# A change to a kernel

A Trainium2 kernel in raw Bass. Each change is traced through the code before it is run; then its result is given, and at the end why.

## The inputs

From the reference program:

~~~python
D_MODEL = 1024
BATCH = 1
SEQ = 256
DEPTH = 1
CHUNK = 64
HEAD_DIM = 64
N_BRANCH = 4
BRANCH_WIDTH = D_MODEL // N_BRANCH
CONV_WIDTH = 3
SC_WIDTH = BRANCH_WIDTH
SB_HEADS = BRANCH_WIDTH // HEAD_DIM
SB_WIDTH = SB_HEADS * HEAD_DIM
SB_BLOCK = 128
RW_HEADS = BRANCH_WIDTH // HEAD_DIM
RW_WIDTH = RW_HEADS * HEAD_DIM
RW_DECAY_LORA = 64
RW_A_LORA = 64
RW_GATE_LORA = 128
RW_GN_EPS = 64e-5
RW_DECAY_SCALE = math.exp(-0.5)
SG_GROUPS = 4
SG_WIDTH = BRANCH_WIDTH
SG_GROUP_WIDTH = SG_WIDTH // SG_GROUPS
SG_CHUNK = 128
D_FF = ((8 * D_MODEL // 3 + 127) // 128) * 128
RMS_EPS = 1e-6
LN_EPS = 1e-5
SC_OFF = 0
SB_OFF = SC_OFF + 3 * SC_WIDTH
RW_OFF = SB_OFF + 3 * SB_WIDTH
RW_COLS = 3 * RW_WIDTH + RW_DECAY_LORA + RW_A_LORA + RW_GATE_LORA
SG_OFF = RW_OFF + RW_COLS
GATE_OFF = SG_OFF + 2 * SG_WIDTH
IN_COLS = GATE_OFF + N_BRANCH * D_MODEL
DEPTH_2 = 2
N_A = DEPTH_2 // 2
N_B = DEPTH_2 - N_A
MIX_WIDTH = D_MODEL
MEM_LEN = 256
MEM_HEADS = 4
SWA_KV_HEADS = 4
EPS = 1e-6
def setup_inputs(seed=0):
    out = dict(first_inputs(seed))
    for name, value in second_inputs(seed + 1).items():
        if name != "x":
            out[name + "_2"] = value
    return out
def setup_inputs(seed=0):
    import zlib
    import numpy as np
    out = dict(_drawn_inputs(seed))
    spreads = {}
    factors = {'gate_b': 3.319,
     'rw_w2': 3.731,
     'rw_a0': 6.818,
     'rw_k_k': 8.0,
     'rw_k_a': 6.116,
     'rw_gn_g': 6.726,
     'rw_gn_b': 8.0,
     'sg_ln_g': 8.0,
     'sg_ln_b': 29.939,
     'sg_b': 5.686,
     'norm_mix_2': 4.231,
     'pool_scale_2': 4.195,
     'kv_norm_2': 8.0,
     'k_norm_2': 21.74,
     'q_norm_2': 22.258,
     'mem_norm_2': 8.0,
     'mem_q_norm_2': 8.0,
     'mem_k_norm_2': 8.0,
     'sinks_2': 64.0,
     'norm_mlp_2': 5.162}
    for name, (base, spread) in spreads.items():
        noise = np.random.default_rng([zlib.crc32(name.encode()), seed]).standard_normal(out[name].shape)
        drawn = base * np.exp(spread * noise) if base else spread * noise
        out[name] = jnp.asarray(drawn.astype(out[name].dtype))
    for name, factor in factors.items():
        out[name] = (out[name] * factor).astype(out[name].dtype)
    return out
~~~

## The kernel

This version passes the check below. Parts that the changes do not touch are left out, as marked.

~~~python
import math
from contextlib import ExitStack
import numpy as np
import concourse.bass as bass
from concourse import mybir
F32 = mybir.dt.float32
F32R = mybir.dt.float32r
BF16 = mybir.dt.bfloat16
ALU = mybir.AluOpType
ACT = mybir.ActivationFunctionType
AX_X = mybir.AxisListType.X
P = 128
T = 256
D = 1024
KT = D // P
BW = 256
DFF1 = ((8 * D // 3 + 127) // 128) * 128
FT1 = DFF1 // P
DFF2 = 4 * D
# ... lines 20 to 26 left out
PG, PGW = 4, 192
LN2 = math.log(2.0)
HEAD_AT = (0, 3, 1, 4, 2, 5, 6, 9, 7, 10, 8, 11)
SLOPE_AT = [2.0 ** (-8.0 * (h + 1) / QH) for h in HEAD_AT]
# ... lines 31 to 36 left out
PAN = {}
# ... lines 38 to 42 left out
_PCOLS = [("mix_g", 8), ("gate_b", 32), ("sc_w", 6), ("mu", 8), ("w0", 2), ("a0", 2), ("k_k", 2),
          ("k_a", 2), ("r_k", 2), ("gn_g", 2), ("gn_b", 2), ("ln_g", 2), ("ln_b", 2), ("ffn_g", 8),
          ("conv", 6 * FT1), ("fin_g", 8), ("mix2_g", 16), ("pool_s", 6), ("kv_g", 8), ("k_g", 1),
# ... lines 46 to 53 left out
_CCOLS = [("ident", 128), ("ones", 128), ("bones", 128), ("eps", 8), ("suffix", 128), ("strict", 128),
          ("incl", 128), ("dist", 384), ("count", 128)]
# ... lines 56 to 65 left out
def shape_constants():
    c = np.zeros((P, NCC), np.float32)
    r = np.arange(P)
    def put(name, a):
        c[:, CC[name]:CC[name] + a.shape[1]] = a
    put("ident", np.eye(P))
    put("ones", np.ones((P, P)))
    put("bones", (r[:, None] // 64 == r[None, :] // 64) * 1.0)
    put("suffix", (r[:, None] >= r[None, :]) * 1.0)
    put("strict", (r[:, None] < r[None, :]) * 1.0)
    put("incl", (r[:, None] <= r[None, :]) * 1.0)
    key = np.arange(2 * P)[None, :]
    own = r[:, None] - r[None, :]
    both = r[:, None] + P - key
# ... lines 80 to 89 stand in the diff
    lv = np.zeros((P, len(JOINS), B64), np.float32)
    row, col = r[:, None] % B64, np.arange(B64)[None, :]
    for i, join in enumerate(JOINS):
        for b in join:
            lv[:, i] += (row // (2 * b) == col // (2 * b)) & (row % (2 * b) < b) & (col % (2 * b) >= b)
    return c, lv
def build(nc, A):
    ctx = ExitStack()
    sems = {}
    def S(name):
        if name not in sems:
            sems[name] = ctx.enter_context(nc.semaphore(name))
        return sems[name]
    base = 16512
    top = [base]
    def place(name, shape, dt=F32, at=None):
        size = int(np.prod(shape[1:])) * (2 if dt == BF16 else 4)
# ... lines 107 to 120 left out
    xh = place("xh", [P, KT, T], F32R)
    xl = place("xl", [P, KT, T], F32R)
# ... lines 123 to 184 left out
    mh = place("mh", [P, KT, T], F32R)
    ml = place("ml", [P, KT, T], F32R)
# ... lines 187 to 198 left out
    poolw = place("poolw", [P, PG, 2, PGW])
# ... lines 200 to 220 left out
    zp = place("zp", [P, 6, T + 16])
    s2 = place("s2", [P, 6, T + 16])
    s4 = place("s4", [P, 6, T + 16])
# ... lines 224 to 230 left out
    wk2 = place("wk2", [P, KT, T], at=max(top[0], h_end["zp"]))
# ... lines 232 to 236 left out
    DB = [nc.alloc_psum_tensor(f"D{i}", [P, 2, T], F32) for i in range(4)]
# ... lines 238 to 244 left out
    POOL_PARTS = [((0, 0, 128), (1, 0, 64)), ((1, 64, 128), (2, 0, 128)),
                  ((3, 0, 128), (4, 0, 64)), ((4, 64, 128), (5, 0, 128))]
    def c(name, lo=0, n=P, rows=slice(0, P)):
        return cst[rows, CC[name] + lo:CC[name] + lo + n]
    def eps(i):
        return cst[:, CC["eps"] + i:CC["eps"] + i + 1]
    def pcol(name, i=0, rows=slice(0, P)):
        return par[rows, PC[name] + i:PC[name] + i + 1]
# ... lines 253 to 280 left out
    W = [("norm", 0)] + [("panel", PAN["rw"] + i) for i in range(4)]
    W += [("rw_low",), ("panel", PAN["sc"]), ("rw_gates",), ("panel", PAN["sc"] + 1), ("rw_cum",), ("rw_square",),
          ("panel", PAN["sc"] + 2), ("panel", PAN["sg"]), ("rw_key",), ("panel", PAN["sg"] + 1), ("rw_scale",), ("rw_mix",),
          ("panel", PAN["sb"]), ("sg_gelu",), ("panel", PAN["sb"] + 1), ("rw_turn",),
          ("panel", PAN["sb"] + 2), ("sg_mean",), ("sc",), ("ahead_lo", PAN["sb"] + 2)]
# ... lines 286 to 294 left out
    for b in range(4):
        fill += [("panel", PAN[f"gate{b}"] + i) for i in range(4)] + ([("panel", PAN[f"out{b}"])] if b < 3 else [])
    slots = []
    for f in fill:
        if WHAT[f[1]][0] not in OUTS:
            slots.append(("begin", f[1]))
        slots.append(f)
    held = [i for i in range(len(slots)) if i + 1 < len(slots) and WHAT[slots[i + 1][1]][0] in OUTS]
    put = {i: [] for i in range(len(slots))}
    put[0].append(("sg_var",))
    put[2] += sbs.pop(0)
    put[3] += sbs.pop(0)
    room = [i for i in range(4, slots.index(("panel", PAN["out2"]))) if i not in held]
    for k, steps in enumerate(sbs):
        put[room[k * len(room) // len(sbs)]] += steps
# ... lines 310 to 313 left out
    for k, steps in enumerate(joined):
        put[room[k]] += steps
    for i, f in enumerate(slots):
        W.append(f)
        W += put[i]
        if WHAT[f[1]][0] in OUTS:
            W.append(("ahead_lo", f[1]))
    W += [("panel", PAN["out3"]), ("merge_split",)]
    sums = {n: [("add_sq", n, i) for i in (1, 2, 3)[:3 if n > 1 else 2]] for n in range(1, 7)}
    wo, mkv = PAN["wo"], PAN["mkv0"]
    W += [("mem_load",), ("panel", wo), ("part", 1, 0), ("panel", wo + 1), ("mem_squares",), ("part", 1, 1), ("add_mem",)]
    W += [("panel", wo + 2), ("part", 1, 2)] + sums[1]
    W += [("begin", wo + 3), ("mem_sum",), ("panel", wo + 3), ("part", 1, 3), ("ahead_lo", wo + 3)]
    W += [("ffn", 0), ("squares", 2)] + sums[2]
    W += [("ahead", mkv), ("begin", mkv), ("root", 2), ("final_norm",), ("panel", mkv), ("parts", 3)]
    m0, q1, k1, q2 = PAN["in0m"], PAN["in1"], PAN["kv"], PAN["in1b"]
    o0, o1 = PAN["wout0"], PAN["wout1"]
    W += [("panel", mkv + 1), ("hn_square", 0)] + sums[3]
# ... lines 332 to 339 stand in the diff
    W += [("ffn", 1), ("parts", 5)] + sums[5]
    W += [("panel", PAN["mkv1"]), ("hn_square", 1), ("panel", PAN["mkv1"] + 1), ("root", 5), ("parts5b",),
          ("panel", q1), ("turn_mv", 1), ("hn", 1), ("square_m", 1), ("ahead", q1 + 1), ("begin", q1 + 1), ("sum_m", 1),
          ("panel", q1 + 1), ("square_s", 0), ("ahead", k1), ("begin", k1), ("score_m", 1), ("sum_s", 0), ("root_s", 0), ("panel", k1),
          ("hn_square", 2), ("begin", k1 + 1), ("exp_m", 1), ("soft_m", 1), ("hn", 2), ("ahead", k1 + 1), ("panel", k1 + 1),
          ("begin", q2), ("ahead", q2), ("turn_p", 1), ("panel", q2), ("square_s", 1), ("turn_v",), ("score_s", 0),
          ("begin", q2 + 1), ("ahead", q2 + 1), ("sum_s", 1), ("pv_m", 1), ("exp_s", 0), ("root_s", 1), ("panel", q2 + 1),
          ("soft_s", 0), ("out_m", 1), ("square_s", 2), ("score_s", 1), ("turn_s", 0), ("sum_s", 2), ("pv_s", 0), ("out_s", 0)]
    W += [("begin", o1), ("root_s", 2), ("exp_s", 1), ("score_s", 2), ("soft_s", 1), ("ahead", o1), ("panel", o1),
          ("ahead", o1 + 1), ("begin", o1 + 1), ("exp_s", 2), ("turn_s", 1), ("panel", o1 + 1), ("pv_s", 1), ("soft_s", 2), ("out_s", 1), ("turn_s", 2),
          ("pv_s", 2), ("out_s", 2), ("ahead", o1 + 2), ("begin", o1 + 2), ("panel", o1 + 2), ("part", 6, 0),
          ("begin", o1 + 3), ("part", 6, 1), ("ahead_hi", o1 + 3), sums[6][0], ("panel", o1 + 3), ("part", 6, 2), ("part", 6, 3),
          sums[6][1], sums[6][2], ("ahead_lo", o1 + 3)]
    W += [("ffn", 2), ("store",)]
# ... lines 354 to 356 left out
    FF = [(NI1, 2, PAN["ffn"], 1), (NI2, 1, PAN["ffn0"], 3), (NI2, 1, PAN["ffn1"], 5)]
# ... lines 358 to 367 left out
    use = 0
    for step in W:
        if step[0] == "panel":
# ... lines 371 to 378 left out
    def projected(eng, name, i):
        sem, count = gread[PAN[name] + i]
        eng.wait_ge(S(sem), count)
    def walk(eng, handlers):
        for step in W:
# ... lines 384 to 410 left out
    def _(sp):
# ... lines 412 to 415 left out
        def run(lo, hi, skip):
            n = (hi - lo) // SLOTS
            with sp.Fori(0, n) as it:
                for u in range(SLOTS):
                    load(Pan(lo + u, it, SLOTS), A["wall"][bass.ds(it * SLOTS + (lo + u - skip), 1), :, :]
                         .rearrange("a p n -> p (a n)"))
            for p in range(lo + n * SLOTS, hi):
# ... lines 423 to 439 left out
        own = Own(pool, "pool_own")
        tt = nc.gpsimd.tensor_tensor
# ... lines 442 to 480 left out
    def _(pe):
        mm = nc.tensor.matmul
        ident, ones, bones = c("ident"), c("ones"), c("bones")
        used = {"g": 0}
        freed = {}
        read_by_dve = [0]
        def free(bank):
            if bank in freed:
                pe.wait_ge(S(freed[bank][0]), freed[bank][1])
        def tile3(out, pan, q, width, hi, lo, start, stop, skip=False):
# ... lines 491 to 496 left out
        def tiles_of(out, pan, w, a_h, a_l, lo=0, hi=4):
# ... lines 498 to 500 left out
        def first_panel(out, pan, count, a_h, a_l):
            order = {XLN["ffn0"]: PAIRS["wout0"], XLN["ffn1"]: PAIRS["wout1"]}.get(count, (0, 1, 2, 3))
            for at, i in enumerate(order):
                pe.wait_ge(S("xl"), count - 3 + at)
# ... lines 505 to 544 left out
        def begin(p):
# ... lines 546 to 548 left out
        def panel(p, upto=4):
            name, i = WHAT[p]
            pan = Pan(p)
            if p in begun:
                lo, args = begun[p]
# ... lines 554 to 614 left out
        def out_pair(name, i, pan, halves=(0, 1)):
            order = PAIRS[name]
            banks = ("G0", "G1", "M0", "M1")
            for half in halves:
                if i < 3:
                    pe.wait_ge(S("xl"), XLN[name] - 3 + i + (half if i == 2 else 0))
# ... lines 621 to 814 left out
        def sb_q(h):
# ... lines 816 to 821 left out
            mm(flat(d1)[:, 256:384], c("suffix"), l3[:, 256:384], skip_group_check=True).then_inc(S("sb_qp"), 1)
        def sb_o(h):
# ... lines 824 to 827 left out
            mm(out[:, 128:256], sbv[:, 1, h * 64:(h + 1) * 64], l3[:, 256:384], start=False, stop=True,
               skip_group_check=True).then_inc(S("sb_op"), 1)
        def ffn(f):
            ni, nu, p0, r0 = FF[f]
# ... lines 832 to 848 left out
            def down_last(i, pan, js):
                pe.wait_ge(S("w_hi"), pan.p + 1)
                for q in range(2):
                    pe.wait_ge(S(f"hid{f}"), nu * i + q + 1)
                    for n in range(8):
                        w_h = whi[:, pan.slot, (2 * n + q) * P:(2 * n + q + 1) * P]
                        for part in (hh, hl):
                            mm(DB[n // 2][:, n % 2, :], w_h, part[:, js % 3, q, :], start=False, stop=False,
                               skip_group_check=True)
                pe.wait_ge(S("w_lo"), pan.p + 1)
                for n in range(8):
                    for q in range(2):
                        w_l = wlo[:, pan.slot, (2 * n + q) * P:(2 * n + q + 1) * P]
                        ins = mm(DB[n // 2][:, n % 2, :], w_l, hh[:, js % 3, q, :], start=False, stop=q == 1,
                                 skip_group_check=True)
# ... lines 864 to 885 left out
            for i in range(4):
                freed[f"D{i}"] = ("x_ready", 4 * FRES[f] + i + 1)
            n = ni * nu
            for b in banks:
                freed[b] = (f"up_read{f}", n)
        def mem_sum():
            free("M0")
            summed(M[0][:, 0, :], mwk, "mem_sum", 0).then_inc(S("mem_st"), 1)
            freed["M0"] = ("mem_rs_read", 1)
        def hn(i):
# ... lines 896 to 899 left out
            freed[bank] = ("hn_read", i + 1)
        two = cst[:, CC["bones"]:CC["bones"] + 65:64]
# ... lines 902 to 906 left out
        def sum_m(l):
# ... lines 908 to 910 left out
            freed["M0"] = ("q_add", 2 * l + 2)
        def sum_s(g):
# ... lines 913 to 915 left out
            freed["M0"] = ("q_add", 5 + g)
        def turn(src, need, sem, bank):
# ... lines 918 to 920 left out
            for s_ in range(2):
                for j in range(2):
                    ins = nc.tensor.transpose(b[:, s_, j * P:(j + 1) * P], src[:, j, s_ * P:(s_ + 1) * P], ident)
            ins.then_inc(S(sem), 1)
        def turn_mv(l):
            turn(mv, (f"mkv{l}", 1), "mv_t", "M0")
            freed["M0"] = ("mvn", l + 1)
        def turn_v():
            turn(vs, ("kv", 1), "vs_t", "M0")
            freed["M0"] = ("vsn", 1)
        def score_m(l):
            pe.wait_ge(S("hn"), l + 1)
            projected(pe, *(("in0q", 0), ("in1", 0))[l])
            for h in range(4):
                j, o = h // 2, 64 * (h % 2)
                free(f"D{h}")
# ... lines 937 to 939 left out
                freed[f"D{h}"] = ("sm_exp", 8 * l + 2 * h + 2)
        def turn_p(l):
            pm, dgm = ((pm0, dgm0), (pm1, dgm1))[l]
            for h in range(4):
                bank, out = f"D{h}", DB[h]
# ... lines 945 to 950 left out
                ins.then_inc(S("turned"), 1)
                freed[bank] = ("copied", 4 * l + h + 1)
        def pv_m(l):
            ptm = (ptm0, ptm1)[l]
            free(f"M{l}")
            pe.wait_ge(S("mvn"), l + 1)
            pe.wait_ge(S("copied"), 4 * l + 4)
            for h in range(4):
                j, o = h // 2, 64 * (h % 2)
                for mt in range(2):
                    ins = mm(M[l][o:o + 64, j, :], mvn[:, mt, h * 64:(h + 1) * 64], ptm[:, h, mt, :],
                             start=mt == 0, stop=mt == 1)
# ... lines 963 to 984 stand in the diff
            for p in range(4 * g, 4 * g + 4):
                b = p % 4
                free(f"D{b}")
                j, o = p // 2, 64 * (p % 2)
                f_ = flat(DB[b])
                mm(f_[:, 0:P], qs[o:o + 64, j, 0:P], ks[o:o + 64, j // 3, 0:P])
                mm(f_[:, P:3 * P], qs[o:o + 64, j, P:T], ks[o:o + 64, j // 3, :]).then_inc(S("scored"), 1)
                freed[f"D{b}"] = ("ws_read", p + 1)
        def turn_s(g):
            for p in range(4 * g, 4 * g + 4):
# ... lines 995 to 1001 left out
                ins.then_inc(S("turned"), 1)
                freed[bank] = ("copied", p + 9)
        def pv_s(g):
# ... lines 1005 to 1018 left out
            freed[bank] = ("xl", 30 + g)
        walk(pe, {"begin": begin, "quarter": quarter, "norm": norm_stat, "root": norm_stat, "panel": panel,
# ... lines 1021 to 1027 left out
                  "turn_v": turn_v, "score_m": score_m, "turn_p": turn_p, "pv_m": pv_m, "pool_mm": pool_mm,
# ... lines 1029 to 1034 left out
    def _(act):
        fn = nc.scalar.activation
        own = Own(act, "act_own")
        def signal(ins, name):
            ins.then_inc(S(name), 1)
        table = [None]
        def tables(name):
            if table[0] != name:
                nc.scalar.preload_act_table_set(name)
                table[0] = name
# ... lines 1045 to 1051 left out
        def split(pan):
# ... lines 1053 to 1056 left out
            signal(fn(whi[:, pan.slot, 0:w], raw[:, pan.slot, 0:w], ACT.Copy), "w_hi")
# ... lines 1058 to 1064 left out
        def square(n, i):
# ... lines 1066 to 1070 left out
            if i == 0:
# ... lines 1072 to 1076 left out
                if n == 4:
                    act.wait_ge(S("pool_d"), 3)
# ... lines 1079 to 1089 left out
        def high(n):
            a, b, pan, _ = NORMS[n]
            reach(act, "pe_panel", pan)
            if b:
                act.wait_ge(S("xl"), b)
# ... lines 1095 to 1105 left out
        def parts(n):
            _, b, pan, (gain, g0) = NORMS[n]
            act.wait_ge(S("xl"), b)
# ... lines 1109 to 1120 left out
        def part(n, i):
            _, b, _, (gain, g0) = NORMS[n]
            act.wait_ge(S("xl"), b)
# ... lines 1124 to 1133 left out
        def ahead(p):
# ... lines 1135 to 1140 left out
        def panel(p):
# ... lines 1142 to 1308 left out
        def ffn(f):
# ... lines 1310 to 1315 left out
            def up(j, pans, js):
                for u, pan in enumerate(pans):
                    if nu == 2:
# ... lines 1319 to 1334 left out
                        signal(fn(sgm[:, u, :], cv[:, u, 0, :], ACT.Tanh, scale=0.5), "silu_e")
# ... lines 1336 to 1356 left out
            def late(i):
                if i == LATE[f][1]:
                    act.wait_ge(S("mem_n"), f + 1)
                    act.wait_ge(S("pe_panel"), PAN[("wo", "wout0")[f]] + 4)
                    for h in range(2):
                        signal(fn(mh[:, 4 * h:4 * h + 4, :], mwk[:, 4 * h:4 * h + 4, :], ACT.Copy), "mem_h")
            def more(pan, ahead):
                q = Pan(pan.p0 + ahead)
                if isinstance(pan.p, int):
                    split_to(pan.p + ahead + 1)
                else:
                    q.p = pan.p + ahead
                    q.turn = pan.turn + (pan.p0 + ahead) // SLOTS - pan.p0 // SLOTS
# ... lines 1370 to 1372 left out
        def mem_load():
# ... lines 1374 to 1376 left out
            act.dma_start(poolw[:], A["pool_w"]).then_inc(S("ld_lora_pool"), 16)
# ... lines 1378 to 1381 left out
        def rows(p):
# ... lines 1383 to 1386 left out
            signal(fn(dst, G[gbank[p]][:, :, :], ACT.Copy), "g_act")
# ... lines 1388 to 1402 left out
        def row_root(k, lo, n):
            act.wait_ge(S("q_add"), (2, 4, 5, 6, 7)[k])
            own(ln(qy[:, lo:lo + n], qa[:, lo:lo + n]))
            signal(fn(qy[:, lo:lo + n], qy[:, lo:lo + n], ACT.Exp, scale=-0.5), "q_y")
# ... lines 1407 to 1410 left out
        def hn(i):
# ... lines 1412 to 1414 left out
            own(ln(hy[:], BANK[HEAD_SUM[i]][:, :, :], bias=eps(EPS6), scale=1.0 / 64))
            signal(fn(hy[:], hy[:], ACT.Exp, scale=-0.5), "hn_y")
        def turn_mv(l):
            act.wait_ge(S("mv_t"), l + 1)
            signal(fn(mvn[:], M[0][:, :, :], ACT.Copy), "mvn")
        def turn_v():
            act.wait_ge(S("vs_t"), 1)
            signal(fn(vsn[:], M[0][:, :, :], ACT.Copy), "vsn")
        def exp_m(l):
            for h in range(4):
                act.wait_ge(S("sm_max"), 4 * l + h + 1)
                for tt in range(2):
                    a = 2 * h + tt
                    signal(fn((pm0, pm1)[l][:, a, :], DB[h][:, tt, :], ACT.Exp, bias=hmax[:, 1, a:a + 1],
                              scale=qt[:, 4 * tt + h:4 * tt + h + 1], accum_out=hmax[:, 2, a:a + 1]), "sm_exp")
        def turn_p(l):
            for h in range(4):
                act.wait_ge(S("turned"), 4 * l + h + 1)
                signal(fn((ptm0, ptm1)[l][:, h, :, :], DB[h][:, :, :], ACT.Copy), "copied")
        def out_m(l):
            act.wait_ge(S("summed"), l + 1)
# ... lines 1436 to 1448 stand in the diff
            own(fn(wmax[:, 0, a], wmax[:, 0, a], ACT.Exp))
            for p in range(4 * g, 4 * g + 4):
                for b, (lo, hi) in enumerate(((0, P), (P, 3 * P))):
                    a = 8 * g + 4 * b + p % 4
                    ins = fn(ss[:, p, lo:hi], ss[:, p, lo:hi], ACT.Exp, bias=wmax[:, 1, a:a + 1],
                             scale=SLOPE_AT[p], accum_out=wmax[:, 2, a:a + 1])
            signal(ins, "ws_exp")
        def turn_s(g):
            for p in range(4 * g, 4 * g + 4):
                act.wait_ge(S("turned"), p + 9)
# ... lines 1459 to 1462 left out
                signal(fn(pt[:, p % 8, :], flat(BANK[TURNED[g > 0][p % 4]])[:, 0:3 * P], ACT.Copy), "copied")
        def out_s(g):
            act.wait_ge(S("summed"), g + 3)
            act.wait_ge(S("pe_panel"), PAN["kv"] + 2)
            signal(fn(mh[:, 2 * g:2 * g + 2, :], BANK[SUMMED[g]][:, :, :], ACT.Copy), "xh")
        walk(act, {"norm": norm, "squares": squares, "root": root, "parts": parts, "parts5b": parts5b, "panel": panel,
# ... lines 1469 to 1475 left out
                   "out_m": out_m, "pool_mm": pool_mm, "exp_s": exp_s, "out_s": out_s, "sum_m": sum_m, "root_s": root_s,
                   "square_m": square_m, "square_s": square_s, "hn_square": hn_square, "part": part, "ahead": ahead, "ahead_hi": ahead, "exp_m": exp_m,
                   "turn_s": turn_s})
    @block.vector
    def _(dve):
        tt, ts, stt = nc.vector.tensor_tensor, nc.vector.tensor_scalar, nc.vector.scalar_tensor_tensor
        own = Own(dve, "dve_own")
        MUL, ADD, SUB, MAX, MIN = ALU.mult, ALU.add, ALU.subtract, ALU.max, ALU.min
        done = [0]
        def signal(ins, name):
            ins.then_inc(S(name), 1)
        def f32(ap):
            return ap.bitcast(F32)
        def split(pan):
            w = PT * P
            dve.wait_ge(S("w_hi"), pan.p + 1)
            signal(tt(wlo[:, pan.slot, 0:w], raw[:, pan.slot, 0:w], f32(whi[:, pan.slot, 0:w]), SUB), "w_lo")
# ... lines 1493 to 1496 left out
        def newton(y, a, n, bias, tmp, read=None):
            ins = stt(tmp, a, n * bias, y, ADD, MUL)
# ... lines 1499 to 1503 left out
            own(stt(tmp, tmp, -0.5 / n, y, MUL, MUL))
            own(stt(y, tmp, 1.5, y, ADD, MUL))
        def low(k, i, src, h, l):
            dve.wait_ge(S("xh"), k)
            signal(tt(l[:, 2 * i:2 * i + 2, :], src, f32(h[:, 2 * i:2 * i + 2, :]), SUB), "xl")
        def low_b(k, slot, src):
            dve.wait_ge(S("branch_h"), k)
            signal(tt(hl1[:, slot, :, :], src, f32(hh1[:, slot, :, :]), SUB), "branch")
        def scaled(dst, src, scale, gain, i, name, g0):
            stt(dst[:, 2 * i, :], src[:, 2 * i, :], pcol(gain, g0 + 2 * i), scale[:], MUL, MUL)
            signal(stt(dst[:, 2 * i + 1, :], src[:, 2 * i + 1, :], pcol(gain, g0 + 2 * i + 1), scale[:], MUL, MUL), name)
        def root(n):
            if n in (3, 5):
                dve.wait_ge(S("stat"), n + 1)
                signal(ts(qe[:], DB[3][:, 0, 0:2], 64e-6 / D, 64e-12, MUL, ADD), "q_add")
            dve.wait_ge(S("rs"), n + 1)
            newton(rstd[:], M[1][:, 0, :], D, 1e-6, rtmp[:], ("rs_read", n + 1))
        def norm(n):
            root(n)
            a, b, _, (gain, g0) = NORMS[n]
            for i in range(4):
                scaled(wk, x, rstd, gain, i, "nrm", g0)
                if i == 0:
                    split_to(1)
                for q in ((0,), (), (1,), (2, 3))[i]:
                    low(b + q + 1, q, wk[:, 2 * q:2 * q + 2, :], xh, xl)
        def add_squares(buf, sem, before, i, last, done):
            dve.wait_ge(S(sem), before + i + 1)
            ins = tt(buf[:, 0:2, :], buf[:, 0:2, :], buf[:, 2 * i:2 * i + 2, :], ADD)
            if i < last:
                own(ins)
            else:
                signal(ins, done)
        def add_sq(n, i):
            add_squares(wk2, "sq", 4 * n, i, 3 if n > 1 else 2, "sq_sum")
        def add_mem():
            for i in (1, 2, 3):
                add_squares(mwk, "mem_sq", 0, i, 3, "mem_sum")
        def windows(i):
            dve.wait_ge(S("g_scaled"), i + 1)
            lo = 4 - 2 * i
# ... lines 1545 to 1582 stand in the diff
                scaled(x, x, rstd, "fin_g", i, "x_ready", 0)
                if i:
                    part(3, i - 1)
            part(3, 3)
            nc.vector.memset(zp[:, :, 0:16], 0.0)
        def parts(n):
            for i in range(4 if n != 3 else 0):
                part(n, i)
        def part(n, i):
            _, b, _, (gain, g0) = NORMS[n]
            pr = {4: PAIRS["wout0"], 6: PAIRS["wout1"]}.get(n, (0, 1, 2, 3))[i]
            dve.wait_ge(S("x_ready"), 4 * (n - 1) + i + 1)
            dve.wait_ge(S("xh"), b + i + 1)
            for k in (2 * pr, 2 * pr + 1):
                ins = stt(xl[:, k, :], x[:, k, :], pcol(gain, g0 + k), f32(xh[:, k, :]), MUL, SUB)
            signal(ins, "xl")
        def ahead(p):
            split_to(p + 3)
        def add_pairs(name, i, p):
            for half in range(2):
# ... lines 1603 to 1608 left out
                signal(tt(x[:, prs, :], x[:, prs, :], ACC[at][:, :, :], ADD), "x_ready")
        def parts5b():
            dve.wait_ge(S("side_h"), 1)
            for k in range(KT):
                ins = stt(ml[:, k, :], x[:, k, :], pcol("kv_g", k), f32(mh[:, k, :]), MUL, SUB)
            signal(ins, "side_l")
        def panel(p):
# ... lines 1616 to 1623 left out
            elif name in RES:
                dve.wait_ge(S("pe_panel"), p + 1)
                signal(tt(x[:, 2 * i:2 * i + 2, :], x[:, 2 * i:2 * i + 2, :], DB[i][:, :, :], ADD), "x_ready")
            elif name in OUTS:
                b = int(name[3])
                for i in range(4):
# ... lines 1630 to 1636 left out
                    signal(stt(out[:, prs, :], sig[:, prs, :], 1.0, G[i % 2 if OUT_EVEN[b] else 1 - i % 2][:, :, :],
                               ADD, MUL), "g_dve")
                    for k in ([i - 1] if i < 3 else [2, 3]) if b else []:
                        if k >= 0:
                            dve.wait_ge(S("g_dve"), 4 * b + k + 1)
                            prs = slice(2 * k, 2 * k + 2)
                            signal(tt(merged[:, prs, :], merged[:, prs, :], sig[:, prs, :], ADD), "merged")
# ... lines 1644 to 1647 left out
            elif name == "rw":
                projected(dve, name, i)
                prs = slice(2 * i, 2 * i + 2)
                own(tt(zs[:, prs, :], z_rw[:, prs, 0:T], z_rw[:, prs, 1:T + 1], SUB))
                stt(zs[:, 2 * i, :], zs[:, 2 * i, :], pcol("mu", 2 * i), z_rw[:, 2 * i, 1:T + 1], MUL, ADD)
                signal(stt(zs[:, 2 * i + 1, :], zs[:, 2 * i + 1, :], pcol("mu", 2 * i + 1),
                           z_rw[:, 2 * i + 1, 1:T + 1], MUL, ADD), "rw_shift")
        def read(p):
# ... lines 1656 to 1658 left out
            if name == "in0m":
                dst = zp[:, 4 - 2 * i:6 - 2 * i, 16:16 + T]
# ... lines 1661 to 1664 left out
        use, OUT_EVEN = 0, {}
        for step in W:
            if step[0] == "panel":
# ... lines 1668 to 1673 left out
        def rw_low():
            dve.wait_ge(S("rw_e"), 1)
            signal(ts(e2[:, 1, :], e2[:, 1, :], 0.5, 0.5, MUL, ADD), "rw_e2")
        def rw_gates():
            dve.wait_ge(S("rw_low_read"), 1)
            own(ts(ew[:], ew[:], 0.5, 0.5, MUL, ADD))
        def rw_cum():
            for jc in range(4):
                j, ch = divmod(jc, 2)
                ins = nc.vector.tensor_tensor_scan(cum[:, jc, 1:P + 1], c("ones"), ew[:, j, ch * P:(ch + 1) * P],
                                                   0.0, MUL, ADD)
# ... lines 1685 to 1729 left out
        def by_matrix(bank, rows=slice(0, P)):
# ... lines 1731 to 1819 left out
        def merge_low(i):
            dve.wait_ge(S("merged"), 8 + i + 1)
            dve.wait_ge(S("xh"), 4 + i + 1)
# ... lines 1823 to 1827 left out
        def ffn(f):
# ... lines 1829 to 1846 left out
            def up(j, pans, js):
                for u, pan in enumerate(pans):
                    if nu == 2:
# ... lines 1850 to 1860 left out
                        for i, sh in ((1, 1), (0, 0)):
                            for s_ in range(2):
                                if i:
                                    dve.wait_ge(S("tap"), 2 * t + s_ + 1)
# ... lines 1865 to 1874 left out
                    else:
# ... lines 1876 to 1879 left out
                        signal(stt(rel[:, js % 3, :, :], GR[js % 3][:, :, :], 0.0,
                                   rstd[:].unsqueeze(1).broadcast_to([P, 2, T]), MAX, MUL), f"up_read{f}")
                        dve.wait_ge(S(f"hid_h{f}"), j + 1)
                        signal(tt(hl[:, js % 3, :, :], hid[:, js % 3, :, :], f32(hh[:, js % 3, :, :]), SUB), f"hid{f}")
# ... lines 1884 to 1886 left out
            def gate(j, u, js):
                t = 2 * j + u
                dve.wait_ge(S("silu_e"), t + 1)
                Step(t, 2, 1)(stt(sgm[:, u, :], sgm[:, u, :], 1.0, cv[:, u, 0, :], ADD, MUL))
                signal(stt(hid[:, js % 3, u, :], sgm[:, u, :], 0.5, cv[:, u, 1, :], MUL, MUL), "prod")
# ... lines 1892 to 1901 left out
            def late(i):
# ... lines 1903 to 1906 left out
                if i == LATE[f][1]:
                    for h in range(2):
                        dve.wait_ge(S("mem_h"), 2 * f + h + 1)
                        ins = tt(ml[:, 4 * h:4 * h + 4, :], mwk[:, 4 * h:4 * h + 4, :], f32(mh[:, 4 * h:4 * h + 4, :]), SUB)
                    signal(ins, "mem_l")
            ffn_walk(dve, f, up, down, done, late if f < 2 else None)
            for i in range(4):
# ... lines 1914 to 1917 left out
                signal(tt(x[:, 2 * i:2 * i + 2, :], x[:, 2 * i:2 * i + 2, :], DB[i][:, :, :], ADD), "x_ready")
        def mem_root():
            dve.wait_ge(S("mem_rs"), 1)
            newton(mrstd[:], M[0][:, 0, :], D, 1e-6, rtmp[:], ("mem_rs_read", 1))
        def mem_scale(l):
            if l:
                dve.wait_ge(S("mem_l"), 1)
            for k in range(KT):
                ins = stt(mwk[:, k, :], mem[:, k, :], pcol("mem_g", 8 * l + k), mrstd[:], MUL, MUL)
            signal(ins, "mem_n")
        def hn(i):
# ... lines 1929 to 1931 left out
            signal(stt(src[:], src[:], gq8[:, i:i + 1], hy[:], MUL, MUL), "hn")
        def by_block(t, lo):
            return t[:, lo:lo + 8].rearrange("p (b h) -> p b h", b=2)
        def row_add(src, lo):
            signal(tt(by_block(qa, lo), src.rearrange("p (b h) -> p b h", b=2),
                      qe[:].unsqueeze(2).broadcast_to([P, 2, 4]), ADD), "q_add")
        def row_newton(k, lo):
            dve.wait_ge(S("q_y"), k + 1)
            y, a, t = qy[:, lo:lo + 8], qa[:, lo:lo + 8], qt[:, lo:lo + 8]
            own(tt(t, a, y, MUL))
            own(stt(t, t, -0.5, y, MUL, MUL))
            own(stt(t, t, 1.5, y, ADD, MUL))
# ... lines 1944 to 1950 left out
        def score_m(l):
# ... lines 1952 to 1956 left out
            for h in range(4):
                a = slice(2 * h, 2 * h + 2)
                signal(stt(hmax[:, 1, a], hmax[:, 0, a], -1.0, qt[:, h:h + 5:4], MUL, MUL), "sm_max")
        def diagonals(out, values):
            signal(tt(out, c("ident").unsqueeze(1).broadcast_to([P, 8, P]), values.unsqueeze(2).broadcast_to([P, 8, P]), MUL),
                   "diag")
        def soft_m(l):
            dve.wait_ge(S("sm_exp"), 8 * l + 8)
            if l == 0:
                dve.wait_ge(S("pe_panel"), PAN["mkv0"] + 2)
            own(nc.vector.reciprocal(hmax[:, 0, :], hmax[:, 2, :]))
            diagonals((dgm0, dgm1)[l][:, :, :], hmax[:, 0, :])
# ... lines 1969 to 1981 stand in the diff
            per = par[:, PC["islope"] + 4 * g:PC["islope"] + 4 * g + 4].unsqueeze(1).broadcast_to([P, 2, 4])
            own(tt(by_block(qt, lo), by_block(qt, lo), per, MUL))
            for p in range(4 * g, 4 * g + 4):
                dve.wait_ge(S("scored"), p + 9)
                for b, (at, end) in enumerate(((0, P), (P, 3 * P))):
                    a = lo + 4 * b + p % 4
                    ins = stt(ss[:, p, at:end], flat(DB[p % 4])[:, at:end], qt[:, a:a + 1],
                              cst[:, CC["dist"] + at:CC["dist"] + end], MUL, ADD)
                signal(ins, "ws_read")
            dve.wait_ge(S("ws_read"), 4 * g + 4)
# ... lines 1992 to 1994 left out
            def heads(name, lo=0):
                at = PC[name] + lo + 4 * g
# ... lines 1997 to 2000 left out
            own(stt(neg_, heads("sinks"), -1.0, neg_, MUL, MIN))
            signal(tt(top_, neg_, heads("sinks"), ADD), "ws_max")
        def soft_s(g):
            a = slice(8 * g, 8 * g + 8)
            dve.wait_ge(S("ws_exp"), g + 1)
            own(tt(wmax[:, 2, a], wmax[:, 2, a], wmax[:, 0, a], ADD))
            own(nc.vector.reciprocal(wmax[:, 2, a], wmax[:, 2, a]))
            if g == 2:
                dve.wait_ge(S("turned"), 12)
            diagonals(dg[:, g % 2, :, :], wmax[:, 2, a])
        def out_s(g):
            low(30 + g, g, BANK[SUMMED[g]][:, :, :], mh, ml)
# ... lines 2013 to 2015 left out
        ts(half[:, 0:32], par[:, PC["gate_b"]:PC["gate_b"] + 32], 0.5, None, MUL)
        tt(gq8[:, 0:2], par[:, PC["mq_g"]:PC["mq_g"] + 2], par[:, PC["mk_g"]:PC["mk_g"] + 2], MUL)
        tt(gq8[:, 2:3], par[:, PC["q_g"]:PC["q_g"] + 1], par[:, PC["k_g"]:PC["k_g"] + 1], MUL)
        signal(ts(half[:, 32:36], par[:, PC["w0"]:PC["w0"] + 4], 0.5, None, MUL), "half")
        dve.wait_ge(S("ld_cst"), 16)
        walk(dve, {"norm": norm, "root": root, "final_norm": final_norm, "pool": windows, "add_sq": add_sq, "add_mem": add_mem, "parts": parts, "parts5b": parts5b,
                   "panel": panel, "rw_low": rw_low, "rw_gates": rw_gates, "rw_cum": rw_cum, "rw_key": rw_key, "rw_square": rw_square, "rw_scale": rw_scale,
# ... lines 2023 to 2026 left out
                   "pool_mm": pool_mm, "sum_m": sum_m, "sum_s": sum_s, "soft_m": soft_m, "score_s": score_s,
                   "soft_s": soft_s, "out_s": out_s, "part": part, "ahead": ahead, "ahead_lo": ahead})
    ctx.close()
def kernel(**a):
    import concourse.bacc as bacc
    from concourse.bass_utils import run_bass_kernel_spmd
    a = {k: np.asarray(v) for k, v in a.items()}
    def tiles(w, order=None, width=P):
# ... lines 2035 to 2046 left out
    def interleave(up, down, nu):
# ... lines 2048 to 2052 left out
        return np.concatenate(parts + [down[n - 1:]])
    w_in = a["w_in"][0]
    sc_o, sb_o, rw_o, sg_o, gate_o = 0, 3 * BW, 6 * BW, 6 * BW + D, 8 * BW + D
    branch = (0, 3, 1, 2)
    outs = ("sc_out", "sg_out", "sb_out", "rw_out")
    gates = [w_in[:, gate_o + b * D:gate_o + (b + 1) * D] for b in branch]
    parts = [tiles(w_in[:, rw_o:rw_o + D]), tiles(w_in[:, sc_o:sc_o + 3 * BW]), tiles(w_in[:, sg_o:sg_o + 2 * BW]),
# ... lines 2060 to 2066 left out
    win2, main = a["w_in_2"], PG * PGW
    wide = 64
    order_q = np.concatenate([np.arange(h * wide, (h + 1) * wide) for h in HEAD_AT])
    rows_out = np.concatenate([order_q, np.arange(QH * wide, D)])
    def by_output(w, order):
        t = w.reshape(4, 2, P, 4, 2, P)[list(order)][:, :, :, list(order)].transpose(3, 4, 0, 1, 2, 5)
        return np.concatenate([panels(u.reshape(-1, P, P)) for u in
# ... lines 2074 to 2089 left out
    def cols(v):
# ... lines 2091 to 2127 left out
~~~

## The check

Each version is built for the chip and then run in the instruction-level simulator with its race detector on. The run must end, and the outputs must be finite and agree with the reference within bounds. A version can fail by a data race, a semaphore race, a deadlock, NaN or inf, wrong values, a read of memory that it has not written, or a refusal by the build. The simulator fills memory that was never written with NaN and refuses most reads of bytes that still belong to an earlier tile.

## Change 1, to the kernel above

~~~diff
--- before.py
+++ after.py
@@ -80,10 +80,9 @@
     put("dist", np.concatenate([np.where(own >= 0, -own, -1e32),
                                 np.where((both >= 0) & (both < P), -both, -1e32)], 1))
     t = np.arange(16)
-    count = [np.tile((1.0 / np.minimum(t + 1, w))[None], (P, 1)) for w in (2, 4, 8, 16)]
-    upper = (r[:, None] >= P // 2) * 1.0
-    put("count", np.concatenate(count + [count[0] * (1 - upper), count[1] * upper, count[2] * (1 - upper),
-                                         count[3] * upper], 1))
+    count = [np.tile((w / np.minimum(t + 1, w))[None], (P, 1)) for w in (2, 4, 8, 16)]
+    upper = (r[:, None] >= P // 2) * np.ones((1, 16))
+    put("count", np.concatenate(count + [(1 - upper) / 2, upper / 4, (1 - upper) / 8, upper / 16], 1))
     e = np.zeros((P, 8))
     e[:, EPS6], e[:, EPS5], e[:, EPSG], e[:, KKB], e[:, ONE] = 1e-6, 1e-5, 64e-5, 10 * LN2, 1.0
     put("eps", e)
@@ -332,8 +331,8 @@
     W += [("panel", PAN["in0q"]), ("hn", 0), ("begin", m0), ("square_m", 0), ("root", 3), ("sum_m", 0), ("score_m", 0), ("turn_mv", 0), ("panel", m0),
           ("exp_m", 0), ("soft_m", 0), ("pool", 0), ("panel", m0 + 1), ("pool", 1),
           ("begin", m0 + 2), ("turn_p", 0), ("panel", m0 + 2), ("pv_m", 0), ("out_m", 0), ("pool", 2)]
-    W += [("pool_mm", 3), ("ahead", o0), ("begin", o0), ("pool_mm", 2), ("panel", o0),
-          ("ahead", o0 + 1), ("begin", o0 + 1), ("pool_mm", 1), ("panel", o0 + 1), ("pool_mm", 0),
+    W += [("ahead", o0), ("pool_mm", 2), ("begin", o0), ("panel", o0),
+          ("ahead", o0 + 1), ("pool_mm", 1), ("begin", o0 + 1), ("panel", o0 + 1),
           ("ahead", o0 + 2), ("begin", o0 + 2), ("panel", o0 + 2), ("part", 4, 0),
           ("begin", o0 + 3), ("part", 4, 1), ("ahead_hi", o0 + 3), sums[4][0], ("panel", o0 + 3), ("part", 4, 2), ("part", 4, 3),
           sums[4][1], sums[4][2], ("ahead_lo", o0 + 3)]
@@ -963,22 +962,29 @@
             ins.then_inc(S("summed"), 1)
             freed[f"M{l}"] = ("xl", 17 if l == 0 else 29)
         def pool_mm(g):
-            n = 3 - g
-            if g == 3:
+            if g == 2:
                 pe.wait_ge(S("ld_lora_pool"), 32)
                 for i in range(3):
                     free(f"D{i}")
-            pe.wait_ge(S("pool_d"), min(n + 1, 3))
-            at = g * PGW
-            for lo, hi in ([(0, 128), (128, 192)], [(0, 64), (64, 192)])[g % 2]:
-                t, o = divmod(at + lo, P)
-                for ck in range(2):
-                    tile, r0, r1 = POOL_PARTS[g][ck]
-                    ins = mm(DB[t // 2][o:o + hi - lo, t % 2, :], poolw[r0:r1, g, ck, lo:hi],
-                             zp[r0:r1, tile, 16:16 + T], start=ck == 0, stop=ck == 1)
-            if g < 3:
-                ins.then_inc(S("pool_p"), 1)
-                freed[f"D{g}"] = ("xl", 17 + n)
+            pe.wait_ge(S("pool_d"), 4 - g)
+            def piece(u, ck, lo, hi, start, stop):
+                t, o = divmod(u * PGW + lo, P)
+                tile, r0, r1 = POOL_PARTS[u][ck]
+                return mm(DB[t // 2][o:o + hi - lo, t % 2, :], poolw[r0:r1, u, ck, lo:hi],
+                          zp[r0:r1, tile, 16:16 + T], start=start, stop=stop, skip_group_check=True)
+            odd, even = (3, 2) if g == 2 else (1, 0)
+            wide, rest = {odd: (64, 192), even: (0, 128)}, {odd: (0, 64), even: (128, 192)}
+            for u in (odd, even):
+                piece(u, u % 2, *wide[u], True, False)
+            for u in (odd, even):
+                piece(u, u % 2, *rest[u], u == even and g == 1, False)
+            for u in (odd, even):
+                piece(u, 1 - u % 2, *wide[u], False, True)
+            for u in (odd, even):
+                ins = piece(u, 1 - u % 2, *rest[u], False, True)
+            ins.then_inc(S("pool_p"), 1)
+            for u in ((2,), (1, 0))[2 - g]:
+                freed[f"D{u}"] = ("xl", 20 - u)
         def score_s(g):
             pe.wait_ge(S("hn"), 3)
             projected(pe, *(("in1", 1), ("in1b", 0), ("in1b", 1))[g])
@@ -1436,13 +1442,11 @@
             act.wait_ge(S("pe_panel"), (PAN["mkv0"] + 2, PAN["kv"] + 2)[l])
             signal(fn(mh[:, 6:8, :], M[l][:, :, :], ACT.Copy), "xh")
         def pool_mm(g):
-            if g == 3:
-                return
-            act.wait_ge(S("turned"), 4)
             act.wait_ge(S("pool_p"), 3 - g)
-            for u in range(2):
-                ins = fn(mh[:, 2 * g + u, :], DB[g][:, u, :], ACT.Copy, scale=pcol("pool_s", 2 * g + u))
-            signal(ins, "xh")
+            for i in ((2,), (1, 0))[2 - g]:
+                for k in (2 * i, 2 * i + 1):
+                    ins = fn(mh[:, k, :], DB[i][:, k % 2, :], ACT.Copy, scale=pcol("pool_s", k))
+                signal(ins, "xh")
         def exp_s(g):
             a = slice(8 * g, 8 * g + 8)
             act.wait_ge(S("ws_max"), g + 1)
@@ -1545,38 +1549,36 @@
             def grown(dst, src, t, n, w):
                 return tt(dst[:, t:t + n, 2 * w - 1:T + 16], src[:, t:t + n, 2 * w - 1:T + 16],
                           src[:, t:t + n, w - 1:T + 16 - w], ADD)
-            def scaled(s_, t, table, win=None):
-                cols = c("count", 16 * table, 16)
-                tt(s_[:, t, 16:32], s_[:, t, 16:32], cols, MUL)
-                return ts(s_[:, t, 32:T + 16], s_[:, t, 32:T + 16],
-                                               1.0 / win if win else cols[:, 15:16], None, MUL)
-            def less(s_, t):
-                return tt(zp[:, t, 16:T + 16], s_[:, t, 16:T + 16], zp[:, t, 16:T + 16], SUB)
+            def first(s_, t, table):
+                return tt(s_[:, t, 16:32], s_[:, t, 16:32], c("count", 16 * table, 16), MUL)
+            def less(s_, t, win):
+                return stt(zp[:, t, 16:T + 16], s_[:, t, 16:T + 16], 1.0 / win, zp[:, t, 16:T + 16], MUL, SUB)
             def mixed(t, table):
-                scaled(s2, t, table)
-                own(scaled(s4, t, table + 1))
-                own(tt(s2[:, t, 16:T + 16], s2[:, t, 16:T + 16], s4[:, t, 16:T + 16], ADD))
-                return less(s2, t)
+                s2_, s4_, z_ = s2[:, t, 16:T + 16], s4[:, t, 16:T + 16], zp[:, t, 16:T + 16]
+                first(s2, t, table)
+                own(first(s4, t, table + 1))
+                own(stt(s2_, s2_, c("count", 16 * table + 64, 1), z_, MUL, SUB))
+                return stt(z_, s4_, c("count", 16 * table + 80, 1), s2_, MUL, ADD)
             own(grown(s2, zp, lo, 2, 1))
             if i == 0:
                 own(grown(s4, s2, 4, 2, 2))
                 own(grown(s2, s4, 4, 2, 4))
                 own(grown(s4, s2, 4, 2, 8))
-                own(scaled(s4, 5, 3, 16))
-                less(s4, 5)
-                ins = mixed(4, 6)
+                own(first(s4, 5, 3))
+                less(s4, 5, 16)
+                ins = mixed(4, 2)
             elif i == 1:
                 own(grown(s4, s2, 2, 2, 2))
                 own(grown(s2, s4, 3, 1, 4))
-                scaled(s4, 2, 1, 4)
-                own(scaled(s2, 3, 2, 8))
-                less(s4, 2)
-                ins = less(s2, 3)
+                first(s4, 2, 1)
+                own(first(s2, 3, 2))
+                less(s4, 2, 4)
+                ins = less(s2, 3, 8)
             else:
                 own(grown(s4, s2, 1, 1, 2))
-                own(scaled(s2, 0, 0, 2))
-                less(s2, 0)
-                ins = mixed(1, 4)
+                own(first(s2, 0, 0))
+                less(s2, 0, 2)
+                ins = mixed(1, 0)
             signal(ins, "pool_d")
         def final_norm():
             for i in range(4):
@@ -1969,13 +1971,11 @@
         def out_m(l):
             low((17, 29)[l], 3, M[l][:, :, :], mh, ml)
         def pool_mm(g):
-            if g == 3:
-                return
-            dve.wait_ge(S("xh"), 17 + 3 - g)
-            for u in range(2):
-                k = 2 * g + u
-                ins = stt(ml[:, k, :], DB[g][:, u, :], pcol("pool_s", k), f32(mh[:, k, :]), MUL, SUB)
-            signal(ins, "xl")
+            for i in ((2,), (1, 0))[2 - g]:
+                dve.wait_ge(S("xh"), 17 + 3 - i)
+                for k in (2 * i, 2 * i + 1):
+                    ins = stt(ml[:, k, :], DB[i][:, k % 2, :], pcol("pool_s", k), f32(mh[:, k, :]), MUL, SUB)
+                signal(ins, "xl")
         def score_s(g):
             lo = 8 + 8 * g
             row_newton(2 + g, lo)
~~~

### Trace

1. The diff, in order.
 - `put("count", ...)`: tables 0–3 become w/min(t+1,w). Tables 4–7 become per-partition constants of 16 columns each.
 - `W`: `pool_mm` 3 and 0 disappear. `pool_mm` 2 now precedes `begin o0`, and `pool_mm` 1 precedes `begin o0+1`.
 - PE `pool_mm`: four pieces per contraction half over D0–D2, with new start flags, `pool_d` wait, `pool_p` increment and `freed` entries.
 - ACT `pool_mm`: the `turned` wait goes; banks are read as (2), then (1, 0).
 - DVE `windows`: `scaled`/`less`/`mixed` are recast with `stt` on zp, s2 and s4.
 - DVE `pool_mm`: the same bank grouping, with `xh` waits and `xl` increments.

2. Constants. The width is 4·16 + 4·16 = 128, which matches `("count", 128)`. `mixed(4, 2)` uses tables 2 and 3 (w = 8, 16), then columns 96 and 112, which are tables 6 and 7: (1-upper)/8 and upper/16. `mixed(1, 0)` uses tables 0 and 1, then columns 64 and 80: (1-upper)/2 and upper/4. The pairs match the windows.

3. Is the recast arithmetic the same? For an early column, s·w/min(t+1,w)·1/w = s/min(t+1,w). Later columns get s/w. `less` computes s/w − z. `mixed` computes s2·a − z into s2, then s4·b + s2 into zp. On each partition one of a, b is zero, giving the right mean minus z. For i=1, tile 2 takes s4 with table 1 and w=4, while tile 3 takes s2 with table 2 and w=8. For i=0, tile 5 takes s4 with table 3 and w=16. The values agree.

4. Is any DVE read-after-write left open in `windows`? `first(s2)` is followed by `own(first(s4))`, and the next `own(stt(s2_...))` precedes the last `stt`. In i=0, `less(s4, 5, 16)` follows `own(first(s4, 5, 3))`. In i=1 both `first` calls stand before or in the `own`. The inner lines of `Own` are left out, but each dependent pair has an `own` between. All the tensors are SBUF with 128 partitions from 0, legal for VectorE, and the scalars in `mixed` are [P,1] fp32.

5. Data for the PE. g=2 waits `pool_d` ≥ 2. Units 3 and 2 read tiles 4, 5 and 3, 4, which `windows(0)` and `windows(1)` finish. g=1 waits 3 and reads tiles 0, 1, 2. Both waits suffice.

6. Where the pieces land (u·192+lo divided by 128); each D tensor is 2·256·4 = 2048 bytes, one bank.
 - u=3: wide 640 → t=5, D2 half 1, rows 0–127. Rest 576 → t=4, D2 half 0, rows 64–127.
 - u=2: wide 384 → t=3, D1 half 1, rows 0–127. Rest 512 → t=4, D2 half 0, rows 0–63.
 - u=1: wide 256 → t=2, D1 half 0. Rest 192 → t=1, D0 half 1, rows 64–127.
 - u=0: wide 0 → t=0, D0 half 0, rows 0–127. Rest 128 → t=1, D0 half 1, rows 0–63.

7. Do the start flags hold for g=2? u=3 wide starts: the bits of all of D2 clear and half 1's are set. u=2 wide does the same for D1. Then both rests go with start False into D2 half 0, where the bits are clear, so they overwrite. The second contraction parts find bits set in every place and add. Complete sums result in D2 and in D1 half 1.

8. g=1, D1: u=1 wide starts on D1 half 0. By the Trainium skill's PSUM page, a first matmul clears bits over the bank and the quadrants it writes, not data. Half 1 is already complete and receives no further matmul, so it keeps its values. Closed.

9. g=1, D0: u=0 wide, ck 0, start True, writes half 0 on rows 0–127 and sets its bits. Next u=1 rest, ck 1, start False, overwrites half 1 rows 64–127, whose bits are clear. Then u=0 rest has `u == even and g == 1`, which is 0 == 0 and 1 == 1: start True. It writes D0[0:64, 1, :], quadrants 0 and 1. Does that touch half 0? The clearing covers the whole 2 KiB bank on these quadrants, so the bits of half 0, rows 0–63 are cleared while its sum is still partial.

10. What follows on those elements? `piece(0, 1, 0, 128, False, True)` writes D0 half 0, rows 0–127, without start. Rows 64–127 have the bit set and add. Rows 0–63 have it clear, so they overwrite. The ck 0 product, over 128 of the 192 contraction rows (tile 0), is lost; only the 64 rows of tile 1 remain. The rest pieces that follow do add correctly: half 1 rows 0–63 had their bits set by the start piece. TensorE matmuls finish in program order, so this occurs on every schedule. `skip_group_check=True` asks for no group check, and the PSUM page says the chip raises no error.

11. Reach of the bad data. ACT copies D0 half 0 to `mh[:, 0]` with `pool_s` column 0, and DVE forms `ml[:, 0]` from the same bank. Both feed the wout0 projection. 64 of the 1024 mixed channels are then missing about two thirds of their contraction, with a pool scale multiplied by 4.195. It is finite and goes into x through the residual.

12. Remaining synchronisation. ACT waits `pool_p` 1, then 2, and the PE increments once per call. D1 is read only after the second. The `xh` order is bank 2 → 18, bank 1 → 19, bank 0 → 20; DVE waits 17+3−i = 18, 19, 20; and `freed` 20−u gives 18, 19, 20. The dropped `turned` ≥ 4 is already met by ACT's own `turn_p(0)`, which waits up to 4 earlier in its stream.

13. Can the new order of `W` deadlock? `out_pair` i=0 waits `xl` at XLN−3; with the pool's last increment at 20 that would be 17, given by `out_m`. i=1 waits 18, after `pool_mm(2)`. i=2 waits 19 and 20, after `pool_mm(1)`. The XLN line is left out, but these match the `freed` numbers, and no cycle appears.

14. Weighing: the synchronisation and window arithmetic close. The start flag on the u=0 rest piece discards a partial sum in D0 half 0, rows 0–63, with certainty. The forecast is finite output that is wrong beyond the bounds.

Verdict before the run: it gives wrong values (chance of passing: 4 in 100).

### Result

The version failed with a data race.

~~~text
PsumBankConflict: PSUM bank conflict (core 0): PE WRITE(D1) and the earlier PE WRITE(D1) both use PSUM bank 3, partitions 0-31, and nothing orders them: the earlier instruction is PE instruction #4039 and engine PE is only synchronized with PE instructions through #4033. PSUM collision: two Tensor Engine matmuls from different row tiles (stationary operands at SBUF partitions 0 and 64, tiling mode 64x128) write the same PSUM bank quadrant (partitions 0-127 and 0-127) without ordering. The PE array runs different row tiles of one tiling mode concurrently; on trn2 this is NRT error 1004 (PSUM_COLLISION) at 4 or more fp32 columns per matmul and silently wrong sums at 1-2 columns.
Prior Instruction I-4239 :  PE Matmult out=[dt.float32@D1_set+256:[[512, 128], [1, 256]]] in=[dt.float32@zp_142_set+1104:[[1632, 64], [1, 256]], dt.float32@poolw_125_set+960:[[1536, 64], [1, 128]]] start_tensor_calc=False stop_tensor_calc=True tile_size=(64, 128) tile_position=(0, 0) 
Current Instruction I-4302 :  PE Matmult out=[dt.float32@D1_set:[[512, 128], [1, 256]]] in=[dt.float32@zp_142_set+104736:[[1632, 64], [1, 256]], dt.float32@poolw_125_set+98752:[[1536, 64], [1, 128]]] start_tensor_calc=False stop_tensor_calc=True tile_size=(64, 128) tile_position=(64, 0) 
~~~

## Trying a fix

The message names two 64-row matmuls into D1, unordered. Its prior line, poolw offset 960 = 2·384+192, is the u=2 wide piece, ck 1, of `pool_mm(2)`: rows 0-63, half 1. Its current line, partition 64 and offset 448 = 384+64, is the u=1 wide piece, ck 0, of `pool_mm(1)`: half 0. Moving `("pool_mm", 1)` before `("begin", o0 + 1)` set it off: the `xl` wait that likely covered `pool_p` 1 now comes later. The repair can make group 1 wait for group 2's completed matmuls. A wait on `pool_p` does this and keeps the new order of `W`. D0 and D2 each belong to one group only. Separately, steps 9 and 10 hold: the u=0 rest start flag discards D0's partial sum, so it becomes False.

~~~diff
--- before.py
+++ after.py
@@ -967,4 +967,6 @@
                 for i in range(3):
                     free(f"D{i}")
+            if g == 1:
+                pe.wait_ge(S("pool_p"), 1)
             pe.wait_ge(S("pool_d"), 4 - g)
             def piece(u, ck, lo, hi, start, stop):
@@ -978,5 +980,5 @@
                 piece(u, u % 2, *wide[u], True, False)
             for u in (odd, even):
-                piece(u, u % 2, *rest[u], u == even and g == 1, False)
+                piece(u, u % 2, *rest[u], False, False)
             for u in (odd, even):
                 piece(u, 1 - u % 2, *wide[u], False, True)
~~~

The last matmul of `pool_mm(2)` raises `pool_p` to 1 after the named prior write, so the wait orders both D1 writes. It is earlier in the same PE stream, so no deadlock arises, and the second increment follows the wait. D0's wide u=0 piece has already cleared all four quadrants, so its rest piece overwrites without a start flag. The remaining risk is a left-out line or another conflict after this point. Chance of passing: 88 in 100.

The patched version passed the check.

The pass confirms that the reported pair is now ordered and the values agree; the patched version was not run on a chip. It cures the race and keeps the new order of `W`. The wait stands before all of group 1's pieces, although the reported later write is in the third piece loop; a wait just before that loop would also order the pair. Neither hunk was tested alone. That `xl` covered `pool_p` was guessed from left-out lines.

## Why change 1 failed

The Trainium skill's PSUM page decides it: matmuls from different row tiles of one tiling mode must not write one bank quadrant unordered. Before the change, the `xl` wait in `("begin", o0 + 1)`, likely for 18, followed ACT's copy of D2, itself behind `pool_p` ≥ 1.

For the flag, the same page's zero-region rule holds: a start clears written bits over the whole bank on its quadrants, so the next matmul without a start overwrites an open sum there.

Harm on a chip is unclear. The skill calls such a collision real, but full-row matmuls stand between the pair, so actual overlap is not shown.

The trace in hindsight. Step 8 closed D1 with "Half 1 is already complete and receives no further matmul". What it says of the written bits is true, but it did not ask whether the writes of the two groups into this one bank are ordered. Step 14 then called the synchronisation closed, although step 12 had checked only PE against ACT and DVE. `POOL_PARTS` shows the missing fact: unit 2's second part has rows 0–63 and unit 1's first has rows 64–127, while step 6 had already placed both wide outputs in D1. Step 13 listed the `xl` waits but looked only for a deadlock, not for the ordering lost when `begin` moved.

Steps 9 and 10 hold on the zero-region rule, and the patched version passes False there. No run shows that fault alone; the race was reported first. Step 14 rested its forecast on that fault alone.

To carry over. When packed matmuls with stationary operands at different start partitions share a PSUM bank, list row tile, mode, bank and quadrants for each, and find the wait or explicit drain that orders each pair of one mode and different row tiles that shares a quadrant. Moving a step past another can remove such a wait even if no wait line is deleted.
